# A change to a kernel

A Trainium2 kernel in Tile. Each change is traced through the code before it is run; then its result is given, and at the end why.

## The inputs

From the reference program:

~~~python
D_MODEL = 1024
BATCH = 1
SEQ = 256
DEPTH = 2
HEAD_DIM = 64
QBLK = 128
SPARSE_QCHUNK = 32
NEG_INF = -1e30
EPS = 1e-6
NSA_HEADS = 4
CMP_BLOCK = 32
CMP_STRIDE = 16
CMP_HIDDEN = 256
SEL_BLOCK = 64
SEL_TOPK = 8
NSA_WINDOW = 512
FORCE_BONUS = 1e4
SWA_HEADS = 4
SWA_KV_HEADS = 2
SWA_WINDOW = 128
MOBA_HEADS = 4
MOBA_BLOCK = 256
MOBA_TOPK = 3
MLA_HEADS = 4
MLA_Q_RANK = 384
MLA_KV_RANK = 128
MLA_NOPE = 64
MLA_ROPE = 32
MLA_V = 64
ROPE_THETA = 10000.0
N_BRANCH = 4
BRANCH_WIDTH = 256
N_GROUPS = 4
EXPERTS_PER_GROUP = 8
N_EXPERTS = N_GROUPS * EXPERTS_PER_GROUP
TOPK_IN_GROUP = 2
D_EXPERT = 256
MOE_BLOCK = 128
QK_NSA_Q = 0
QK_NSA_KC = 1
QK_NSA_KS = 2
QK_NSA_KW = 3
QK_SWA_Q = 4
QK_SWA_K = 5
QK_MOBA_Q = 6
QK_MOBA_K = 7
QK_MLA_Q = 8
QK_MLA_K = 9
N_QK = 10
D_IN = sum(IN_SIZES)
kernel_name = 'hybrid_nsa_swa_moba_mla_hmoe_trunk'
_drawn_inputs = setup_inputs
def setup_inputs(seed: int = 0) -> dict:
    key = jax.random.key(seed)
    ks = jax.random.split(key, 24)
    f32 = jnp.float32
    L = DEPTH
    D = D_MODEL
    def nrm(k, shape, fan_in, s=1.0):
        return (s * fan_in ** -0.5) * jax.random.normal(k, shape, f32)
    def gain(k, shape):
        return 1.0 + 0.05 * jax.random.normal(k, shape, f32)
    return {
        'x': jax.random.normal(ks[0], (BATCH, SEQ, D), f32),
        'c': jax.random.normal(ks[1], (BATCH, D), f32),
        'w_ada': nrm(ks[2], (L, D, 6 * D), D, 0.5),
        'b_ada': 0.02 * jax.random.normal(ks[3], (L, 6 * D), f32),
        'norm_gain': gain(ks[4], (L, 2, D)),
        'w_in': nrm(ks[5], (L, D, D_IN), D),
        'qk_gain': gain(ks[6], (L, N_QK, HEAD_DIM)),
        'cmp_pe': 0.02 * jax.random.normal(ks[7], (L, 2, CMP_BLOCK, HEAD_DIM), f32),
        'cmp_w1': nrm(ks[8], (L, 2, CMP_BLOCK * HEAD_DIM, CMP_HIDDEN), CMP_BLOCK * HEAD_DIM),
        'cmp_w2': nrm(ks[9], (L, 2, CMP_HIDDEN, HEAD_DIM), CMP_HIDDEN),
        'swa_sinks': jax.random.normal(ks[10], (L, SWA_HEADS), f32),
        'lat_gain_q': gain(ks[11], (L, MLA_Q_RANK)),
        'lat_gain_kv': gain(ks[12], (L, MLA_KV_RANK)),
        'rope_gain': gain(ks[13], (L, 2, MLA_ROPE)),
        'w_uq': nrm(ks[14], (L, MLA_Q_RANK, MLA_HEADS * (MLA_NOPE + MLA_ROPE)), MLA_Q_RANK),
        'w_ukv': nrm(ks[15], (L, MLA_KV_RANK, MLA_HEADS * (MLA_NOPE + MLA_V)), MLA_KV_RANK),
        'w_branch': nrm(ks[16], (L, N_BRANCH, BRANCH_WIDTH, D), BRANCH_WIDTH),
        'w_out': nrm(ks[17], (L, D, D), D),
        'w_coarse': nrm(ks[18], (L, D, N_GROUPS), D),
        'b_coarse': 0.01 * jax.random.normal(ks[19], (L, N_GROUPS), f32),
        'w_fine': nrm(ks[20], (L, D, N_EXPERTS), D),
        'b_fine': 0.01 * jax.random.normal(ks[21], (L, N_EXPERTS), f32),
        'w13': nrm(ks[22], (L, N_EXPERTS, D, 2 * D_EXPERT), D),
        'w2': nrm(ks[23], (L, N_EXPERTS, D_EXPERT, D), D_EXPERT),
    }
def setup_inputs(seed=0):
    import zlib
    import numpy as np
    out = dict(_drawn_inputs(seed))
    spreads = {}
    factors = {'qk_gain': 5.55,
     'cmp_pe': 8.0,
     'swa_sinks': 14.029,
     'lat_gain_q': 8.0,
     'lat_gain_kv': 6.852,
     'rope_gain': 7.624,
     'b_coarse': 7.047,
     'b_fine': 8.0}
    for name, (base, spread) in spreads.items():
        noise = np.random.default_rng([zlib.crc32(name.encode()), seed]).standard_normal(out[name].shape)
        drawn = base * np.exp(spread * noise) if base else spread * noise
        out[name] = jnp.asarray(drawn.astype(out[name].dtype))
    for name, factor in factors.items():
        out[name] = (out[name] * factor).astype(out[name].dtype)
    return out
~~~

## The kernel

This version passes the check below. Parts that the changes do not touch are left out, as marked.

~~~python
import math
from contextlib import ExitStack
import concourse.bass as bass
import concourse.tile as tile
from concourse import mybir
from concourse.bass import ds
from concourse._compat import with_exitstack
FT = mybir.dt.float32
FR = mybir.dt.float32r
BF = mybir.dt.bfloat16
I32 = mybir.dt.int32
U32 = mybir.dt.uint32
AF = mybir.ActivationFunctionType
OP = mybir.AluOpType
AX = mybir.AxisListType
S, D, DEPTH = 256, 1024, 2
KT = D // 128
EPS = 1e-6
NE, DE = 32, 256
# ... lines 20 to 103 left out
STOP = DEPTH
# ... lines 105 to 167 left out
            sbuf = all(a.tensor.name[:2] not in ("at", "mm") for a in [out] + ins)
# ... lines 169 to 213 left out
def kernel_body(ctx, tc, x_in, c_in, w_ada, b_ada, norm_gain, w_in, qk_gain, cmp_pe, cmp_w1, cmp_w2,
                      swa_sinks, lat_gain_q, lat_gain_kv, rope_gain, w_uq, w_ukv, w_branch, w_out,
                      w_coarse, b_coarse, w_fine, b_fine, w13, w2, consts, out):
    nc = tc.nc
    M = Clock()
    V, A, G, T = (Engine(M, e, g) for e, g in zip("VAGP", (nc.vector, nc.scalar, nc.gpsimd, nc.tensor)))
    SL = _slopes()
    cst = ctx.enter_context(tc.tile_pool(name="cst", bufs=1))
    sb = ctx.enter_context(tc.tile_pool(name="sb", bufs=1))
# ... lines 223 to 231 left out
    def pg(shape, dt=FT):
        return T_("pg", shape, dt)
    def at(shape, dt=FT):
        t = ps.tile(shape, dt, name="at", tag="at", bufs=4)
        M.tile("at", 4, t.tensor.name)
# ... lines 237 to 241 left out
    plan, tiles, free = [], {}, {"ring": NRING, "pg": 0}
    nxt = [0]
    def unit(key, *dmas, tag="ring"):
        plan.append((key, dmas, tag))
    def advance():
        while nxt[0] < len(plan):
            key, dmas, tag = plan[nxt[0]]
            if tag == "any":
                tag = "ring" if free["ring"] or free["pg"] < 2 else "pg"
            m = 2 if tag == "pg" and len(dmas[0]) == 5 else 1
            if free[tag] < m:
                return
            free[tag] -= m
            if tag == "ring":
                t = [T_("ring", [128, 2048])]
            else:
                t = [pg([128, 1024]) for _ in range(m)]
            if len(t) == 1 and len(dmas[0]) == 5:
                dmas = [(0, 2048, dmas[0][2], dmas[0][4])]
            for i, d in enumerate(dmas):
                o0, o1, n, src = d[:4]
                d = t[0][:, o0:o1] if m == 1 else t[i]
                nc.sync.dma_start(d.rearrange("p (k n) -> p k n", n=n) if n else d, src)
            tiles[key] = t[0] if m == 1 else t
            M.t["D"] = max([M.t["D"]] + [M.free(a.tensor.name) for a in t]) + (1.5 if tag == "pg" and m == 1 else 2.9)
            for a in t:
                M.known(a, M.t["D"] + 2.0)
            nxt[0] += 1
    def done(key):
        t = tiles.pop(key)
        if isinstance(t, list):
            free["pg"] += len(t)
        else:
            free["pg" if key[0] == "w2" else "ring"] += 1
        advance()
    def piece(key, c, n):
        t = tiles[key]
        return t[c // 1024][:, c % 1024:c % 1024 + n] if isinstance(t, list) else t[:, c:c + n]
    DIN = w_in.shape[2]
    def two(key, n, src, off, row, tag="any"):
        m = 1024 // n
        whole = dap(src, off, [[row, 128], [128 * row, 2 * m], [1, n]])
        unit(key, *[(0, 1024, n, dap(src, off + i * m * 128 * row, [[row, 128], [128 * row, m], [1, n]]), whole)
                    for i in range(2)], tag=tag)
    def plan_key(key):
        kind, l = key[0], key[1]
        if kind == "ada":
            _, _, g, k = key
            two(key, 1024, w_ada, (l * D + k * 256) * 6 * D + g * 1024, 6 * D, "ring" if g < 2 else "any")
        elif kind == "in":
            _, _, c, hf = key
            c0, n = CH[c] if c < 5 else (GATE0 + (c - 5) * 512, 512)
            if c < 5:
                unit(key, (0, 4 * n, n, dap(w_in, (l * D + hf * 512) * DIN + c0,
                                            [[DIN, 128], [128 * DIN, 4], [1, n]])))
            else:
                two(key, 512, w_in, (l * D + hf * 512) * DIN + c0, DIN)
        elif kind == "cmp":
            _, _, i, hf = key
            unit(key, (0, 2048, 256, dap(cmp_w1, ((l * 2 + i) * 2048 + hf * 1024) * 256,
                                         [[256, 128], [128 * 256, 8], [1, 256]])))
        elif kind == "mla":
            unit(key, (0, 1152, 384, dap(w_uq, l * 384 * 384, [[384, 128], [128 * 384, 3], [1, 384]])),
                 (1152, 1664, None, dap(w_ukv, l * 128 * 512, [[512, 128], [1, 512]])))
        elif kind == "br":
            two(key, 1024, w_branch, (l * 4 + key[2]) * 256 * D, D)
        elif kind == "out":
            _, _, n, hf = key
            two(key, 512, w_out, (l * D + hf * 512) * D + n * 512, D)
        elif kind == "w13":
            _, _, e, hf = key
# ... lines 313 to 319 stand in the diff
                unit(key, *[(512 * r, 512 * (r + m), 512, dap(w2, ((l * NE + e) * DE + r * 128) * D + 512 * k,
                                                              [[D, 128], [128 * D, m], [1, 512]]))
                            for r in range(0, 2, m)], tag="pg")
    X = {}
    K = cst.tile([128, C_TABLES], FT, name="K")
    crow = T_("smb", [8, 128])
    A.dma_start(crow, dap(c_in, 0, [[128, 8], [1, 128]]))
    nc.sync.dma_start(K, consts[:, :C_TABLES])
    prow, cw2 = {}, {}
    def load_rows(l, eng):
        t = prow[l] = T_("smb", [R_N, 128])
        eng.dma_start(t[R_NORM:R_NORM + 16], dap(norm_gain, l * 2 * D, [[128, 16], [1, 128]]))
        eng.dma_start(t[R_QK:R_QK + 10].rearrange("p (a b) -> p a b", a=2),
                      dap(qk_gain, l * 640, [[64, 10], [0, 2], [1, 64]]))
        yield
        eng.dma_start(t[R_LQ:R_LQ + 3], dap(lat_gain_q, l * 384, [[128, 3], [1, 128]]))
        eng.dma_start(t[R_LKV:R_LKV + 1], dap(lat_gain_kv, l * 128, [[128, 1], [1, 128]]))
        yield
        eng.dma_start(t[R_PE:R_PE + 32], dap(cmp_pe, l * 4096, [[128, 32], [1, 128]]))
        yield
        for i in range(2):
            r = R_TWOS + 8 if i else R_B
            eng.dma_start(t[r:r + 16], dap(b_ada, (6 * l + 3 * i) * D, [[128, 16], [1, 128]]))
    wr = cst.tile([128, KT, 40], FT, name="wr")
    G.memset(wr, 0.0)
    rbs = cst.tile([128, DEPTH, 40], FT, name="rbs")
    G.memset(rbs, -1e30)
    rgains = cst.tile([128, DEPTH, 2, 32], FT, name="rgains")
    sinks_ = cst.tile([128, DEPTH, 4], FT, name="sinks")
    tri_f = T_("smb", [128, 128])
    here = set()
    def load_weights(l):
        for j in range(2):
            nc.sync.dma_start(wr[:, j::2, 0:4], dap(w_coarse, (l * D + j) * 4, [[8, 128], [1024, KT // 2], [1, 4]]))
            nc.sync.dma_start(wr[:, j::2, 8:40], dap(w_fine, (l * D + j) * 32, [[64, 128], [8192, KT // 2], [1, 32]]))
    def load_cw2(l):
        cw2[l] = T_("cw2", [128, 2, 2, 64])
        A.dma_start(cw2[l], dap(cmp_w2, l * 2 * 256 * 64, [[64, 128], [16384, 2], [8192, 2], [1, 64]]))
    def load_rest():
        load_cw2(0)
        yield
        A.dma_start(sinks_, dap(swa_sinks, 0, [[0, 128], [4, DEPTH], [1, 4]]))
        A.dma_start(rgains, dap(rope_gain, 0, [[0, 128], [64, DEPTH], [32, 2], [1, 32]]))
        here.add("rest")
        yield
        A.dma_start(rbs[:, :, 0:4], dap(b_coarse, 0, [[0, 128], [4, DEPTH], [1, 4]]))
        A.dma_start(rbs[:, :, 8:40], dap(b_fine, 0, [[0, 128], [32, DEPTH], [1, 32]]))
        yield
        load_weights(0)
        yield
        for _ in load_rows(1, A):
            yield
        A.dma_start(tri_f, consts[:, C_TRI:C_TRI + 128])
    ID = K[:, C_ID:C_ID + 128]
    one = cst.tile([128, 1], FT, name="one")
    V.memset(one, 1.0)
    ones = one.to_broadcast([128, 128])
    prm, prs, mlg, nsink = [], [], [], []
    def params(l):
        p = mmb()[:, 0:R_N]
        T.transpose(p, prow[l], ID[0:R_N, 0:R_N])
        t = cst.tile([128, R_N], FT, name=f"prm{l}")
        V.tensor_copy(t[:, 0:R_TWOS], p[:, 0:R_TWOS])
        p = mmb()[:, 0:2 * R_N].rearrange("p (j r) -> p j r", j=2)
        for j in range(2):
            for h in range(2):
                T.matmul(p[64 * h:64 * h + 64, j], prow[l][:, j::2], ID[0:R_N, 0:R_N], start=True, stop=True)
        for j in range(2):
# ... lines 388 to 434 left out
        A.activation(th, c, AF.Tanh, scale=0.5)
        V.scalar_tensor_tensor(u, th, 1.0, c, op0=OP.add, op1=OP.mult)
        V.tensor_scalar(cs, u, 0.5, None, op0=OP.mult)
    MOD = {}
# ... lines 439 to 447 left out
    PART = ("sh1", "sc1", "g1", "sh2", "sc2", "g2")
# ... lines 449 to 465 left out
    def ada_pe(l, part):
# ... lines 467 to 475 left out
        def evac():
            st["r"] = T_("gt", [128, 512])
            A.activation(st["r"], st["p"], AF.Copy)
# ... lines 479 to 483 left out
        def rows(n):
            if n == 0:
                MOD[l, "g2"] = pg([128, D])
            p = at([128, 512])
            T.matmul(p, strips_b[:, n:n + 1].to_broadcast([128, 128]), st["r"], start=True, stop=True)
            A.activation(MOD[l, "g2"][:, 512 * n:512 * n + 512], p, AF.Copy)
# ... lines 490 to 492 left out
    def ada_v(l, part, pool=False):
        st = {}
        def mul(k, i):
# ... lines 496 to 499 left out
            if pool:
                first = k == i == 0 and part != 2
                A.activation(a if first else w, w, AF.Copy, scale=c)
# ... lines 503 to 511 left out
        def sums():
# ... lines 513 to 517 left out
            A.activation(st["r"], p, AF.Copy)
        def cols():
            put(l, part, strip_columns(st["r"], ID[:, 0:128:64], twos=part > 2))
        def rows():
            for n in range(2):
# ... lines 523 to 525 left out
                A.activation(a, p, AF.Copy, scale=0.5)
# ... lines 527 to 534 left out
    def router_bias(l):
        r = T_("smb", [128, 40])
        def products():
            t = T_("gt", [128, KT, 40])
            V.tensor_tensor(t, wr, MOD[l, "sh2"][:, :, None].to_broadcast([128, KT, 40]), op=OP.mult)
            V.tensor_reduce(r, t.rearrange("p k e -> p e k"), axis=AX.X, op=OP.add)
# ... lines 541 to 545 left out
        return [(None, products, None, 0), (None, total, None, 0)]
# ... lines 547 to 571 left out
    def norm_row():
# ... lines 573 to 576 left out
        A.activation(XT["r"], p[:, 0:256], AF.Copy)
# ... lines 578 to 580 left out
    def split(hi, lo, src, eng=None):
        A.activation(hi, src, AF.Copy)
        (eng or V).tensor_tensor(lo, src, hi, op=OP.subtract)
# ... lines 584 to 609 left out
    def chunk_fin(c):
        lo, n = CH[c]
        def f(p):
            for t in range(2):
                for a, b, to, at_ in DEST:
# ... lines 615 to 625 left out
                    A.activation((VV[to] if to in VV else R[to])[:, t, k:k + j - i], src, AF.Copy)
# ... lines 627 to 630 left out
    def shift_row(l):
# ... lines 632 to 639 left out
        A.activation(r, p, AF.Copy)
        XT["sr"] = r
    def shift_rows():
# ... lines 643 to 645 left out
        A.activation(XT["sr"], p, AF.Copy)
# ... lines 647 to 655 left out
    def unnormed(l, kt):
        hi, lo = (H[i][kt // 4][:, kt % 4] for i in ("uh", "ul"))
        a = MOD[l, "A1"][:, kt:kt + 1]
        A.activation(hi, XT[kt // 2][:, kt % 2], AF.Copy, scale=a)
# ... lines 660 to 665 left out
        A.activation(hi, g, AF.Identity, bias=b)
# ... lines 667 to 709 left out
    def out_units(l):
# ... lines 711 to 728 left out
        def mm(f, k, c0, c1):
            if f == 0 and k == 0:
                st["acc", c0] = [mmb()[:, 0:c1 - c0], mmb()[:, 0:c1 - c0]]
            w = st["w"].pop((f, k, c0))[:, :, 0:c1 - c0]
            hi, lo = st["m", f]
            for t in range(2):
                for j, (a, b) in enumerate(((lo, 0), (hi, 0), (hi, 1))):
                    T.matmul(st["acc", c0][t], a[:, k, 128 * t:128 * t + 128], w[:, b],
                             start=f == 0 and k == 0 and j == 0, stop=f == 1 and k == 3 and j == 2)
            if f == 1 and k == 3:
                residual1(l, c0, c1, st["acc", c0])
# ... lines 740 to 811 left out
    def attend(qf, kf, vf, slopes, table, take, gate=None, sinks=None):
# ... lines 813 to 824 left out
        def s4(i, d):
            s, rc = d["s"], d["rc"]
            for e in range(2):
                for c0, c1, t in ((0, 128, 0), (128, 384, 1)):
                    A.activation(s[:, e, c0:c1], s[:, e, c0:c1], AF.Copy, scale=rc[:, 2 * t + e:2 * t + e + 1])
# ... lines 830 to 837 left out
        def s6(i, d):
            pt = pg([128, 768])
            d["pa"], d["pb"] = pt[:, 0:512].rearrange("p (e c) -> p e c", e=2), pt[:, 512:768].rearrange("p (e c) -> p e c", e=2)
            A.activation(d["pa"], d["p"][0], AF.Copy)
            A.activation(d["pb"], d["p"][1], AF.Copy)
# ... lines 843 to 880 left out
    def g_nsa(l):
# ... lines 882 to 910 left out
        yield [compressed(l, kT2, qT, gg, oa),
               attend(lambda h: half(qT, h), lambda h: half(kT, h, 0), lambda h, k: VV["A"][:, k, 0:64],
                      SL[0], C_DM, lambda i, o: A.activation(ob[:, i], o, AF.Copy), gate=gg[:, 1])]
# ... lines 914 to 916 left out
        def add(i, o):
            V.tensor_tensor(oa[:, i], oa[:, i], o, op=OP.add)
            take(i, oa[:, i])
        yield from attend(lambda h: half(qT, h), lambda h: half(kT, h, 1), lambda h, k: VV["A"][:, k, 64:128],
                          SL[0], C_DM, add, gate=gg[:, 2])
    def compressed(l, kT2, qT, gg, oa):
# ... lines 923 to 945 left out
        A.activation(hs, hid, AF.Copy)
# ... lines 947 to 954 left out
        A.activation(th, p, AF.Tanh, scale=0.5)
        yield
        V.scalar_tensor_tensor(hT, th, 1.0, p, op0=OP.add, op1=OP.mult)
# ... lines 958 to 1006 left out
        V.tensor_tensor(s, s, bc(m), op=OP.subtract)
# ... lines 1008 to 1018 left out
        V.tensor_tensor(s, s, bc(rcc), op=OP.mult)
# ... lines 1020 to 1025 left out
        A.activation(pc, p, AF.Copy)
# ... lines 1027 to 1034 left out
        A.activation(oa, o2, AF.Copy)
# ... lines 1036 to 1069 left out
    def g_mla(l):
# ... lines 1071 to 1106 left out
        for t in range(2):
# ... lines 1108 to 1112 left out
            A.activation(q[:, t], p, AF.Copy)
            A.activation(kv[:, t], p2, AF.Copy)
# ... lines 1115 to 1183 left out
    STEPS0 = {2: "n", 4: "a", 5: "a", 6: "a", 7: "aara01.w2.", 8: "s3.b4.s5.es6.s7.s.s"}
    STEPS1 = {0: "a", 1: "a", 2: "n", 3: "a", 4: "aa", 5: "a", 6: "r", 7: "01.w2.", 8: "s3.b4.s5.es6.s7.s.s"}
    STEPS = (STEPS0, STEPS1)
    STREAMS = "n sb m"
    held = [0]
# ... lines 1189 to 1191 left out
    def ada(l, part):
        how = HOW[l][part]
        return ada_pe(l, part) if how == "p" else ada_v(l, part, how == "g")
    def fill_list(l):
        m, u = out_units(l)
        def rh(q, mm=False):
            f = router_part(l, q)
            if mm:
                f()
            else:
                H["rh", q] = f
        def rm(q):
            H["rh", q]()
        base, projs = [], {}
        for o in ORDER.split():
            if o[0] == "c":
                base += gemm_units(l, int(o[1]), CH[int(o[1])][1], chunk_fin(int(o[1])))
            elif o[0] == "g":
                gemm, projs[o[1:]] = gate_units(l, int(o[1]), int(o[2]))
                base += gemm
            else:
                base += projs[o[1:]]
            if o[0] == "p" and o[2] == "0":
                cut = len(base)
        base.insert(cut + 2, m[0])
        r = [(None, lambda q=q: rh(q), None, 0) for q in range(3)]
        g = [(None, lambda q=q: rm(q), None, 0) for q in range(3)]
        out = u[0][:4] + [m[1]] + u[0][4:] + u[1][:2] + r[0:1] + u[1][2:4] + r[1:2] + u[1][4:8] + g[0:2]
        out += u[2][:4] + r[2:3] + u[2][4:] + g[2:3]
        rbias = router_bias(l)
        if l == 0:
            rest = load_rest()
            side = [(None, lambda: next(rest, None), None, 0)] * LOADN
            side += ada(0, 3) + rbias + ada(0, 2) + ada(0, 4) + [(None, lambda: params(1), None, 0.1)] + ada(1, 1)
            side += [(None, lambda: V.tensor_copy(tri, tri_f), None, 0)]
        else:
            side = ada(1, 4) + ada(1, 3) + rbias + ada(1, 2)
        first = gemm_units(l, 0, CH[0][1], first_fin, ("uh", "ul")) + [(None, lambda: gate_tile(l), None, 0)]
        loads = LOADN if l == 0 else 0
        every = (len(base) * LASTS[l] - SIDE[l]) / (len(side) - loads)
        side = [(len(first) + (int(i * LOADS) if i < loads else SIDE[l] + int(every * (i + 1 - loads))), x_)
                for i, x_ in enumerate(side)]
        extra = {len(first) + CMP_AT: [("cmp", l, k, j) for j in range(2) for k in range(2)],
                 len(first) + MLA_AT: [("mla", l)]}
        base = first + base
        keys, n = [], 0
        for i, x_ in enumerate(base):
            keys.append(x_[2])
            keys += extra.get(i, [])
            while n < len(side) and i + 1 >= side[n][0]:
                keys.append(side[n][1][2])
                n += 1
        keys += [x_[1][2] for x_ in side[n:]] + [x_[2] for x_ in out]
        return base + out, side, len(base) + 6, keys
    P1 = 2
    P2 = 2
    P3 = 4
    P4 = P4_
    SPL_AT = (1, 1)
    ON_POOL = ()
    POOL_SPL = ((), ())
    XRING = 3
    CMP_AT, MLA_AT = 17, 40
    SIDE = (0, 8)
    LASTS = (0.98, 0.98)
    LOADS = 2.0
    LOADN = 8
# ... lines 1259 to 1264 stand in the diff
            if key is not None and key not in seen:
                seen.add(key)
                plan_key(key)
        for k in range(4):
            add(("ada", 0, 1, k))
        for l in range(DEPTH):
            for k in range(2):
                add(("in", l, 0, k))
            for k in range(4):
                add(("ada", l, 0, k))
            for key in (KEYS or {}).get(l) or fills[l][3]:
                add(key)
            for key in fills[l][3]:
                add(key)
            KREC[l] = [k for k in dict.fromkeys(fills[l][3]) if k]
            for k in range(4):
                add(("ada", l, 5, k))
            for p in range(NE // 4):
                for b in range(2):
                    for hf in range(2):
                        for s in range(2):
                            add(("w13", l, expert(p, b, s), hf))
# ... lines 1287 to 1293 stand in the diff
    def mixers(l):
        fill, side, limit, _ = fills[l]
        pos = {"s": 0, "m": 0, "out": 0, "side": 0, "due": 0.0}
        def splits(most=AHEAD, mark=False, one=False):
            while pos["s"] < len(fill) and pos["out"] < min(most, AHEAD):
                s = fill[pos["s"]]
                if s[0] not in (None, "need"):
                    if s[2] not in tiles:
                        break
                    if mark:
                        rec("p")
                    s[0]()
                    pos["out"] += 1
                    pos["s"] += 1
                    if one:
                        return True
                    continue
                pos["s"] += 1
            return False
        def rec(c):
            R_.append(c)
            CUR[0] = (l, len(R_) - 1)
        R_ = REC[l] = []
        def step():
            m = fill[pos["m"]]
            m[1]()
            if m[0] is not None and m[0] != "need":
                pos["out"] -= 1
            pos["m"] += 1
            pos["s"] = max(pos["s"], pos["m"])
        def when():
            if pos["m"] >= limit and pos["side"] < len(side) or pos["m"] >= len(fill):
                return None
            m = fill[pos["m"]]
            if m[0] == "need":
                return 0.0 if m[1]() else None
            if m[0] is None:
                return 0.0 if (m[2] is None or m[2] in tiles) and held[0] <= 3 else None
            return m[4](M) if pos["s"] > pos["m"] else None
        def aside(force):
            if pos["side"] == len(side):
                return False
            at_, u = side[pos["side"]]
            if u[2] is not None and u[2] not in tiles or held[0] > 3:
                return False
            if not force:
                busy, now = max(M.t["V"], M.t["G"]) - M.t["P"], M.t["P"]
                if pos["due"] > now or pos["m"] < at_ - (EARLY if busy < VIDLE else 0) or busy > VBUSY and pos["m"] < at_ + LATE:
                    return False
            M.last = 0.0
            rec("a")
            u[1]()
            pos["due"] = max(pos["due"], M.last + MARG)
            pos["side"] += 1
            return True
        free["pg"] = 0
        R.clear()
        OT.clear()
        M.reset()
        for i, t in enumerate(t for key, t in tiles.items() if key[0] != "w2"):
            M.t["D"] = 2.9 * i - LOADED[l]
            for a in t if isinstance(t, list) else [t]:
                M.known(a, max(0.0, M.t["D"] + 2.0))
        for i in ("uh", "ul"):
            H[i] = [pg([128, 4, 256], FR) for _ in range(2)]
        if not l:
            tables()
        turned_, normed_ = [], []
# ... lines 1362 to 1493 left out
        live = {st[4]: st for st in streams}
# ... lines 1495 to 1574 left out
    def residual1(l, c0, c1, acc):
        if c0 == 0:
            H["ss"] = sm(6)
        for t in range(2):
            m = T_("gt", [128, 512])[:, 0:c1 - c0]
            V.tensor_tensor(m, acc[t], MOD[l, "g1"][:, c0:c1], op=OP.mult)
# ... lines 1581 to 1583 left out
    def router_part(l, q):
# ... lines 1585 to 1589 left out
        for i in range(2):
            kt = 2 * q + i
            if q != 1:
                A.activation(h2[:, kt % 4], p[:, i], AF.Copy, scale=a[:, kt:kt + 1])
# ... lines 1594 to 1600 left out
    rk = cst.tile([128, 2, NE // 2], FT, name="rk")
    W = cst.tile([128, 2, 3, NE // 2], FR, name="W")
    NRt = cst.tile([1, NE // 4 + 1], I32, name="NRt")
# ... lines 1604 to 1652 left out
        V.scalar_tensor_tensor(rk, p, 1.0, oh, op0=OP.add, op1=OP.mult)
# ... lines 1654 to 1661 left out
                V.scalar_tensor_tensor(nr[0:1, 0:8], cm[0:1], float(m * CAP), nr[0:1, 0:8], op0=OP.is_gt, op1=OP.add)
            V.tensor_reduce(nr[0:1, 8:9], nr[0:1, 0:8], axis=AX.X, op=OP.max)
            V.tensor_copy(NRt, nr[0:1])
        def weights():
            V.tensor_reduce(den, ec, axis=AX.X, op=OP.add)
            V.scalar_tensor_tensor(den, e2, 1.0, den, op0=OP.add, op1=OP.mult)
            w3 = w1.rearrange("p (t i) -> p t i", t=2)
            V.reciprocal(w3[:, :, 0], den)
            V.tensor_scalar(w3[:, :, 0], w3[:, :, 0], 0.5, None, op0=OP.mult)
            V.tensor_tensor(w3[:, :, 1], w3[:, :, 0], e2, op=OP.mult)
            for t in range(2):
                V.tensor_tensor(W[:, t, 2].rearrange("p (u s) -> p u s", s=2), *[
                    o12[:, t, i, 0:16].rearrange("p (s u) -> p u s", s=2) for i in range(2)], op=OP.add)
            V.tensor_tensor(o12, o12, w3[:, :, :, None].to_broadcast([128, 2, 2, 32]), op=OP.mult)
            ws = T_("smb", [128, 2, 16])
            for t in range(2):
                V.tensor_reduce(ws[:, t].rearrange("p (u s) -> p u s", s=2), o4[:, t], axis=AX.X, op=OP.add)
            split(W[:, :, 0], W[:, :, 1], ws)
        return most, further, weights
    iota = K[:, C_IOTA:C_IOTA + 64]
    def selection(rks, n):
        page = pg([128, 1024], FR)
        sel = page[:, 0:128 * n].rearrange("p (t e s) -> p t e s", t=2, e=n)
        for t in range(2):
            V.tensor_tensor(sel[:, t], iota[:, None, :].to_broadcast([128, n, 64]),
                            rks[:, t, :, None].to_broadcast([128, n, 64]), op=OP.is_equal)
        return sel, page[:, 512:512 + 128 * n].rearrange("p (i t) -> p i t", t=256)
    def selection_t(sel, st, n):
        p = at([128, n // 2, 256])
        for i in range(n // 2):
            for t in range(2):
                T.transpose(p[:, i, 128 * t:128 * t + 128],
                            sel[:, t, 2 * i:2 * i + 2].rearrange("p e s -> p (e s)").bitcast(FT), ID)
        A.activation(st, p, AF.Copy)
    def slot_weights(sel, ws, n):
        p = at([128, n // 2, 3, 2])
        for i in range(n // 2):
            for t in range(2):
                T.matmul(p[:, i], sel[:, t, 2 * i:2 * i + 2].rearrange("p e s -> p (e s)"),
                         ws[:, t, :, 2 * i:2 * i + 2], start=t == 0, stop=t == 1)
        w, m = sm(n // 2), sm(n)
        m = m.rearrange("p (b i) -> p b i", b=2)
        for e in range(2):
            r = slice(64 * e, 64 * e + 64)
            V.tensor_reduce(w[r], p[r, :, 0:2, e], axis=AX.X, op=OP.add)
            V.tensor_copy(m[r, 0], p[r, :, 2, e])
        V.tensor_scalar(m[:, 1], m[:, 0], -1.0, 1.0, op0=OP.mult, op1=OP.add)
        return w, m
    def gather_bank(l, sel, n, q, xg, eng):
        m = 64 * n
        p = at([128, 2, m])
        for i in range(2):
            kt = 2 * q + i
            c = 0
            for t in range(2):
                for src in (H["hh"], H["hl"]):
                    T.matmul(p[:, i], by_twos(src[t], kt), sel[:, t].rearrange("p e s -> p (e s)"),
                             start=c == 0, stop=c == 3)
                    c += 1
        for i in range(2):
            kt = 2 * q + i
            a, b = MOD[l, "A2"][:, kt:kt + 1], MOD[l, "sh2"][:, kt:kt + 1]
            if eng is V:
                V.tensor_scalar(xg[kt // 4][:, kt % 4], p[:, i], a, b, op0=OP.mult, op1=OP.add)
            else:
                A.activation(xg[kt // 4][:, kt % 4], p[:, i], AF.Identity, bias=b, scale=a)
    def first_half(p, m):
        t = T_("gt", [128, 512])
# ... lines 1730 to 1736 stand in the diff
        g = T_("gt", [128, 2, 256])
        for b in range(2):
            V.scalar_tensor_tensor(g[:, b], th, m[b], t[:, 256:512], op0=OP.mult, op1=OP.mult)
        return g
    def hidden_t(g):
        p = at([128, 2, 2, 128])
        for b in range(2):
# ... lines 1744 to 1750 stand in the diff
        y = pg([128, 2, 512], FR)
        for c in cols:
            V.scalar_tensor_tensor(g[:, c], p[:, c], w, gate[:, c], op0=OP.mult, op1=OP.mult)
        for c in cols:
            split(y[:, 0, c], y[:, 1, c], g[:, c])
        return y
    def scatter(acc, st, y, n, last=False, c=slice(0, 512)):
        for t in range(2):
            for j in range(2):
                T.matmul(acc[t][n][:, c], st[:, 128 * t:128 * t + 128], y[:, j, c], start=False, stop=last and j == 1,
                         skip_group_check=c.start > 0)
    def more_rounds(l, acc):
        tot = nc.values_load(NRt[0:1, 8:9], min_val=0, max_val=3)
        with tc.If(tot > 0):
            with tc.For_i(0, NE // 4) as pi:
                rks = T_("sm", [128, 2, 2])
                V.tensor_copy(rks, rk[:, :, ds(2 * pi, 2)])
                wsl = T_("sm", [128, 2, 3, 2], FR)
                V.tensor_copy(wsl, W[:, :, :, ds(2 * pi, 2)])
                rounds = nc.values_load(NRt[0:1, ds(pi, 1)], min_val=0, max_val=3)
                with tc.For_i(0, rounds):
                    V.tensor_scalar(rks, rks, float(-CAP), None, op0=OP.add)
                    sel, st = selection(rks, 2)
                    selection_t(sel, st, 2)
                    w, m = slot_weights(sel, wsl, 2)
                    xg = [pg([128, 4, 128]) for _ in range(2)]
                    for q in range(4):
                        gather_bank(l, sel, 2, q, xg, V)
                    ms, t1 = [m[:, b] for b in range(2)], None
                    for b in range(2):
                        p = at([128, 512])
                        for k in range(KT):
                            for e in range(2):
                                t = T_("gt", [128, 512])
                                G.dma_start(t, w13[l, ds(pi + (16 * b + 8 * e), 1),
                                                    256 * (k // 2) + k % 2:256 * (k // 2) + 256:2, :]
                                                  .rearrange("a p n -> p (a n)"))
                                T.matmul(p[64 * e:64 * e + 64], xg[k // 4][:, k % 4, 64 * e:64 * e + 64], t, start=k == 0,
                                         stop=k == KT - 1)
                        if b == 0:
                            t1 = first_half(p, ms[0])
                    gT = hidden_t(swiglu(p, t1, ms))
                    for n in range(2):
                        p = at([128, 512])
                        for b in range(2):
                            for k in range(2):
                                for e in range(2):
                                    t = T_("gt", [128, 512])
                                    G.dma_start(t, w2[l, ds(pi + (16 * b + 8 * e), 1), 128 * k:128 * k + 128,
                                                      512 * n:512 * n + 512].rearrange("a p n -> p (a n)"))
                                    T.matmul(p[64 * e:64 * e + 64], gT[:, b, k, 64 * e:64 * e + 64], t,
                                             start=b == 0 and k == 0, stop=b == 1 and k == 1)
                        y = weighted(p, w, MOD[l, "g2"][:, 512 * n:512 * n + 512])
                        for t in range(2):
                            for j in range(2):
                                T.matmul(acc[t][n], st[:, 0, 128 * t:128 * t + 128], y[:, j], start=False, stop=False)
    def experts(l):
        units = ada_pe(l, 5)
        def filler(n):
            for _ in range(n):
                units.pop(0)[1]()
        acc = {}
        def seeds(t):
            acc[t] = [mmb(), mmb()]
            for n in range(2):
                T.matmul(acc[t][n], ID, X[t][:, 512 * n:512 * n + 512], start=True, stop=False)
        filler(1)
# ... lines 1818 to 1822 left out
        def lo(q):
            for t in range(2):
                c = slice(256 * q, 256 * q + 256)
                V.scalar_tensor_tensor(H["hl"][t][:, c], X[t][:, c], rs[:, t:t + 1], H["hh"][t][:, c], op0=OP.mult,
                                       op1=OP.subtract)
        for h in range(2):
            for t in range(2):
                c = slice(512 * h, 512 * h + 512)
                A.activation(H["hh"][t][:, c], X[t][:, c], AF.Copy, scale=rs[:, t:t + 1])
        mm()
        filler(4)
        most, further, weights = route(l, rs, lo)
        seeds(1)
        NP = NE // 4
        SEL, ST, SW, SM, XG = {}, {}, {}, {}, {}
        def prep_sel(q):
            SEL[q], ST[q] = selection(rk[:, :, 4 * q:4 * q + 4], 4)
            XG[q] = [pg([128, 4, 256]) for _ in range(2)]
        def prep_t(q):
            selection_t(SEL[q], ST[q], 4)
            SW[q], SM[q] = slot_weights(SEL[q], W[:, :, :, 4 * q:4 * q + 4], 4)
        def prep_g(q, b, eng=None):
            gather_bank(l, SEL[q], 4, b, XG[q], eng or (V if b % 2 else A))
        def first(p, b):
            q, i = divmod(p, 2)
            h = at([128, 512])
            for k in range(KT):
                for e in range(2):
                    key = "w13", l, expert(p, b, e), k // 4
                    c = 128 * i + 64 * e
                    T.matmul(h[64 * e:64 * e + 64], XG[q][k // 4][:, k % 4, c:c + 64], piece(key, (k % 4) * 512, 512),
                             start=k == 0, stop=k == KT - 1)
                if k % 4 == 3:
                    for e in range(2):
                        done(("w13", l, expert(p, b, e), k // 4))
            return h
        def masks(p):
            return [SM[p // 2][:, b, p % 2:p % 2 + 1] for b in range(2)]
        def second(p, gT):
            ys = [at([128, 512]) for _ in range(2)]
            for b in range(2):
                for n in range(2):
                    for k in range(2):
                        for e in range(2):
                            w = tiles[("w2", l, expert(p, b, e), k)]
                            T.matmul(ys[n][64 * e:64 * e + 64], gT[:, b, k, 64 * e:64 * e + 64],
                                     w[:, 512 * n:512 * n + 512], start=b == 0 and k == 0, stop=b == 1 and k == 1)
                    if b:
                        ys[n] = weighted(ys[n], SW[p // 2][:, p % 2:p % 2 + 1], MOD[l, "g2"][:, 512 * n:512 * n + 512])
                for k in range(2):
                    for e in range(2):
                        done(("w2", l, expert(p, b, e), k))
            return ys
        halves = slice(0, 256), slice(256, 512)
        def residual2(n, c):
            d = slice(512 * n + c.start, 512 * n + c.stop)
            V.tensor_copy(X[0][:, d], acc[0][n][:, c])
            A.activation(X[1][:, d], acc[1][n][:, c], AF.Copy)
            if l == DEPTH - 1:
                for t, eng in enumerate((nc.sync, A)):
                    eng.dma_start(dap(out, t * 128 * D + d.start, [[D, 128], [1, d.stop - d.start]]), X[t][:, d])
        def second_last(p, gT):
            i = p % 2
            st, w, g2 = ST[p // 2][:, i], SW[p // 2][:, i:i + 1], MOD[l, "g2"]
            for t in range(2):
                X[t] = pg([128, D])
            y = [at([128, 512]) for _ in range(2)]
            def products(n, b):
                for k in range(2):
                    for e in range(2):
                        c = tiles[("w2", l, expert(p, b, e), n)]
                        T.matmul(y[n][64 * e:64 * e + 64], gT[:, b, k, 64 * e:64 * e + 64], c[:, 512 * k:512 * k + 512],
                                 start=b == 0 and k == 0, stop=b == 1 and k == 1)
                for e in range(2):
                    done(("w2", l, expert(p, b, e), n))
            products(0, 0)
# ... lines 1899 to 1908 stand in the diff
                scatter(acc, st, y1, 1, True, c)
                residual2(1, c)
                if l + 1 < DEPTH:
                    q = 2 + c.start // 256
                    XT[q] = transpose_bank(X, q)
        prep_sel(0)
        most()
        for i in range(1, 4):
            lo(i)
        free["pg"] += P4[l]
        advance()
        for b in range(4):
            prep_g(0, b, V if b > 1 else A)
        further()
        weights()
        ys = None
        for p in range(NP):
            q, i = divmod(p, 2)
            nxt = q + 1 < NP // 2
            if nxt and i == 0:
                prep_sel(q + 1)
# ... lines 1930 to 1939 stand in the diff
            h = first_half(h, masks(p)[0])
            g = swiglu(first(p, 1), h, masks(p))
            if p == 0:
                filler(2)
            if p:
                for n in range(2):
                    scatter(acc, ST[(p - 1) // 2][:, (p - 1) % 2], ys[n], n)
            if nxt:
                prep_g(q + 1, 3 * i)
            gT = hidden_t(g)
            if nxt and i == 0:
                prep_g(q + 1, 1)
# ... lines 1952 to 1961 stand in the diff
    for i in range(NRING):
        free["ring"] += 1
        advance()
        if i == XRING:
            for t in range(2):
                X[t] = pg([128, D])
                nc.sync.dma_start(X[t], dap(x_in, t * 128 * D, [[D, 128], [1, D]]))
        if i:
            next(rows, None)
            next(rows, None)
    silu_c()
    for k, u in enumerate(ada_pe(0, 1)):
        if k == 4:
            params(0)
        u[1]()
    turn(0)
    turn(1)
    for l in range(STOP):
        mixers(l)
        experts(l)
_INS = ['x', 'c', 'w_ada', 'b_ada', 'norm_gain', 'w_in', 'qk_gain', 'cmp_pe', 'cmp_w1', 'cmp_w2', 'swa_sinks',
        'lat_gain_q', 'lat_gain_kv', 'rope_gain', 'w_uq', 'w_ukv', 'w_branch', 'w_out', 'w_coarse', 'b_coarse',
        'w_fine', 'b_fine', 'w13', 'w2']
_OUT = ((1, S, D), 'float32')
def kernel(**inputs):
    import numpy as _np
    import concourse.bacc as _bacc
    import concourse.tile as _tile
    from concourse import mybir as _mybir
    from concourse.bass_utils import run_bass_kernel_spmd as _run
    nc = _bacc.Bacc("TRN2", target_bir_lowering=False, num_devices=1)
    arrays, args = {}, []
    for name in _INS:
        a = _np.ascontiguousarray(inputs[name])
        arrays[f"in_{name}_dram"] = a
        args.append(nc.dram_tensor(f"in_{name}_dram", a.shape, _mybir.dt.from_np(a.dtype), kind="ExternalInput").ap())
    k = shape_constants()
    arrays["in_consts_dram"] = k
    args.append(nc.dram_tensor("in_consts_dram", k.shape, _mybir.dt.from_np(k.dtype), kind="ExternalInput").ap())
    args.append(nc.dram_tensor("out_0_dram", _OUT[0], _mybir.dt.from_np(_np.dtype(_OUT[1])),
                               kind="ExternalOutput").ap())
    with _tile.TileContext(nc) as tc:
        kernel_body(tc, *args)
    r = _run(nc, [arrays], core_ids=[0])
    return r.results[0]["out_0_dram"]
~~~

## The check

Each version is built for the chip and then run in the instruction-level simulator with its race detector on. The run must end, and the outputs must be finite and agree with the reference within bounds. A version can fail by a data race, a semaphore race, a deadlock, NaN or inf, wrong values, a read of memory that it has not written, or a refusal by the build. The simulator fills memory that was never written with NaN and refuses most reads of bytes that still belong to an earlier tile. Tile gives a tile its slot at its first write; tiles of one tag take their slots in the order in which the code first writes them, while other ready work may be reordered; a deadlock over slots is found when the kernel is built. The race detector takes semaphore waits and drains, with what follows from them, as order. Queue order serves between TensorE's matmuls and transposes, except in the row-tile case below; on another engine it does not order a compute instruction's write after an earlier compute instruction's read, whatever the distance. It also counts as data races, when nothing orders them, two engines on one PSUM bank and 32-partition quadrant, reads included; two matmuls from different row tiles of one tiling mode into one bank and quadrant; and two Pool instructions in which different Q7 cores both read or both write the same 16 partitions, the cores being counted from each operand's start partition. A wait on an engine's compute instruction covers its earlier compute instructions. Most reads of SBUF or PSUM bytes last written under another tensor's name are refused, padding included.

## Change 1, to the kernel above

~~~diff
--- before.py
+++ after.py
@@ -313,7 +313,7 @@
             two(key, 1024, w13, ((l * NE + e) * D + hf * 512) * 512, 1024)
         else:
             _, _, e, k = key
-            if e % 8 < NE // 4 - 1:
+            if e % 8 < LAST:
                 unit(key, (0, 1024, None, dap(w2, ((l * NE + e) * DE + k * 128) * D, [[D, 128], [1, D]])), tag="pg")
             else:
                 m = 1 if k and e >= 16 else 2
@@ -1259,6 +1259,7 @@
     fills = [fill_list(l) for l in range(DEPTH)]
     def expert(p, b, s):
         return p + 16 * b + 8 * s
+    LAST = NE // 4 - 1
     def plan_all():
         seen = set()
         def add(key):
@@ -1287,7 +1288,7 @@
                 for i in range(2):
                     for j in range(2):
                         for s in range(2):
-                            add(("w2", l, expert(p, i, s), j) if p < NE // 4 - 1 else ("w2", l, expert(p, j, s), i))
+                            add(("w2", l, expert(p, i, s), j) if p < LAST else ("w2", l, expert(p, j, s), i))
     def tables():
         H["tab"] = pg([128, 1024])
         A.dma_start(H["tab"][:, 0:C_TRI - C_TABLES], consts[:, C_TABLES:C_TRI])
@@ -1730,7 +1731,8 @@
         A.activation(t, p, AF.Copy, scale=m)
         return t
     def swiglu(p, t, m):
-        V.scalar_tensor_tensor(t, p, m[1], t, op0=OP.mult, op1=OP.add)
+        for c in (slice(0, 256), slice(256, 512)):
+            V.scalar_tensor_tensor(t[:, c], p[:, c], m[1], t[:, c], op0=OP.mult, op1=OP.add)
         th = T_("gt", [128, 256])
         A.activation(th, t[:, 0:256], AF.Tanh, scale=0.5)
         V.scalar_tensor_tensor(th, th, 1.0, t[:, 0:256], op0=OP.add, op1=OP.mult)
@@ -1744,7 +1746,8 @@
             for k in range(2):
                 T.transpose(p[:, b, k], g[:, b, 128 * k:128 * k + 128], ID)
         t = T_("gt", [128, 2, 2, 128])
-        A.activation(t, p, AF.Copy)
+        for b in range(2):
+            A.activation(t[:, b], p[:, b], AF.Copy)
         return t
     def weighted(p, w, gate, cols=(slice(0, 512),)):
         g = T_("gt", [128, 512])
@@ -1899,10 +1902,11 @@
             products(0, 1)
             y0 = weighted(y[0], w, g2[:, 0:512])
             products(1, 0)
+            products(1, 1)
+            y1 = weighted(y[1], w, g2[:, 512:1024], halves)
+            more_rounds(l, acc)
             scatter(acc, st, y0, 0, True)
             residual2(0, slice(0, 512))
-            products(1, 1)
-            y1 = weighted(y[1], w, g2[:, 512:1024], halves)
             if l + 1 < DEPTH:
                 turn(0)
             for c in halves:
@@ -1930,10 +1934,8 @@
             if l + 1 < DEPTH and p == 2:
                 load_weights(l + 1)
                 load_cw2(l + 1)
-            if p == NP - 1:
-                if l + 1 < DEPTH:
-                    tables()
-                more_rounds(l, acc)
+            if l + 1 < DEPTH and p == NP - 1:
+                tables()
             h = first(p, 0)
             if p == 0:
                 prep_t(0)
@@ -1952,10 +1954,9 @@
                 prep_g(q + 1, 2)
             elif nxt:
                 prep_t(q + 1)
-            if p < NP - 1:
+            if p < LAST:
                 ys = second(p, gT)
-            else:
-                second_last(p, gT)
+        second_last(LAST, gT)
     plan_all()
     rows = load_rows(0, nc.sync)
     free["ring"] -= NRING
~~~

### Trace

1. The diff, hunk by hunk.
 - `plan_key`: `NE // 4 - 1` becomes `LAST` in the choice of w2 unit layout.
 - `LAST = NE // 4 - 1` is added in the kernel's body, after `fills`.
 - `plan_all`: same replacement for the order of w2 keys.
 - `swiglu`: one [128,512] VectorE instruction becomes two of 256 columns, from an `at` bank into a `gt` tile.
 - `hidden_t`: one ScalarE copy of [128,2,2,128] becomes two of [128,2,128], from one `at` bank into one `gt` tile.
 - `second_last`: `products(1, 1)` and `y1` move before `scatter(acc, st, y0, 0, True)`, and `more_rounds(l, acc)` is placed between them.
 - The expert loop: `more_rounds` is removed from the head of trip 7, and `tables()` stays.
 - Loop tail: `second_last(LAST, gT)` is called after the loop.

2. `LAST`. It is 32 // 4 - 1 = 7. `plan_key` and `plan_all` are closures, and `plan_all()` is called after the assignment. The printed `fill_list` neither reads `LAST` nor calls `plan_key`. With `expert(p, b, s)` = p + 16b + 8s, e % 8 is p, so trips 0 to 6 use the whole-row layout and trip 7 the column layout, as before. The w2 key order for p = 7 is (n=0,b=0), (0,1), (1,0), (1,1). `second_last` consumes in just that order, so `tiles[...]` finds each key. This closes on `products(0, 0)` through `products(1, 1)`.

3. Loop structure. Trip 7 has p = 7 and q, i = 3, 1, so `nxt` is false. It runs `tables()` for l = 0, `first`, `swiglu`, the scatters of trip 6, and `gT = hidden_t(g)`. Then `p < LAST` is false and the loop ends. `gT` still names trip 7's tile when `second_last(LAST, gT)` runs, and inside it `i = p % 2` gives 1. Nothing else stands between. Trips 0 and 3 still reach `ys = second(p, gT)`.

4. `swiglu`. `t` is fully written by `A.activation(t, p, AF.Copy, scale=m)`. The halves 0:256 and 256:512 cover all 512 columns, each in place over equal ranges. One tensor input is in PSUM (`p`) and the other in SBUF (`t`), so the one-PSUM-tensor-input limit of the Trainium skill's PSUM page is met. `m[1]` is [128,1]: in `more_rounds`, `sm(2)` viewed as b=2, i=1 gives `m[:, b]` of one column. The Tanh reads `t[:, 0:256]`, a cross-engine dependency on the first half. The final product reads `t[:, 256:512]` written by VectorE itself. Both are tile accesses recorded in the dependency history. The matmuls into `p` all precede both reads in code.

5. `hidden_t`. `p` is 2·2·128·4 = 2048 bytes, one bank. Question: can ScalarE read `p[:, 0]` while TensorE still transposes into `p[:, 1]`? The Trainium skill's PSUM page makes any two engines on one bank and quadrant a collision, disjoint columns included. In code order all four transposes come before both copies, and Tile serializes same-bank pairs of two engines within a tensor, not by bytes. The first copy therefore waits for the b = 1 transposes too. Output `t[:, b]` for b = 0, 1 covers the whole tile before `gT[:, b, k, ...]` is read.

6. `y1` moved ahead. `y[1]` gets `products(1, 0)` with start at k = 0 and `products(1, 1)` with stop at k = 1. `weighted` then reads it. For e = 0 and e = 1 the outputs are partitions 0-63 and 64-127, separate quadrants, so one start does not clear the other's bits. The order inside each group is unchanged. `y[0]` and `y[1]` are separate `at` tiles. `halves` fills columns 0:512 of `y1`, in both its hi and lo parts.

7. Accumulation in `acc`. Seeds use start=True; scatters of p = 0 to 6 use start=False, stop=False. `more_rounds` adds with start=False, stop=False, now after the trip 6 scatters rather than before. `scatter(acc, st, y0, 0, True)` follows it and stops. For n = 1 the halves also come after. The sum contains the same terms, and no read of `acc` occurs before: `residual2(0, ...)` stands after `more_rounds`. Only rounding order changes.

8. What `more_rounds` reads at its new place. `rk`, `W` and `NRt` are `cst` tiles written by `route`. `H["hh"]` and `H["hl"]` are read in `gather_bank`; trip 7 and the moved lines do not rewrite them (`tables()` writes `H["tab"]` only). `MOD[l, "A2"]`, `MOD[l, "sh2"]` and `MOD[l, "g2"]` are not rebound in between. `X[t] = pg([128, D])` rebinds X earlier, but `more_rounds` never reads X, and the seeds already took the old one. `turn(0)`, whose body is left out, comes after.

9. PSUM slots. `acc` holds four `mmb` tiles. The `at` tag has four slots. At the new place `h`, the transpose bank and both `y` banks have had their last reader in code, since `y0` and `y1` are already evacuated. The loop body takes one `at` tile at a time. No `at` tile lives across the block.

10. Pages. Question: does holding `hh` and `hl` longer starve the `pg` tag, and does `X[t] = pg(...)` before the block hold two slots? A slot comes at first write, and X is first written in `residual2`, after the block. If `hh` and `hl` are four pages (their allocation is left out), the comparison at the innermost loop, apart from the budgeted weight pages, is:
 - Before: hh/hl 4, `ys` of trip 6 2, SEL[3] 1, XG[3] 2, g2 1, tab 1, loop 4 = 15.
 - After: hh/hl 4, y0/y1 2, SEL[3] 1, g2 1, tab 1, loop 4 = 13.
 XG[3] has its last reader in `first(7, 1)`. hh/hl count equally on both sides, so their exact number does not matter.

11. Budgeted pages. Each `done` of a w2 piece frees a page of the budget and calls `advance`. The sequence of `done` calls is identical, so `free` takes the same values and the same tags are chosen. The prefetch DMAs now come before the block in code. They need slots whose last readers are matmuls of `first`, also before the block, so no cycle runs through the block. y0 and y1 are first written before it: outside pages are then 4+2+1+1+1 = 9, still under the 15 above. After the block X takes two pages, while hh and hl have been released.

12. `sm` and `gt`. Previously `SW[3]` and `SM[3]` lived across the block. Now both have had their last reader, in `weighted` and `swiglu`. The `gt` tile `gT` ends with `products(1, 1)`. The block's demand meets fewer live tiles of these tags.

13. Races around the block. y0 and y1 are written by VectorE and ScalarE through `split` before the block and read by TensorE after it; Tile places the waits. In `residual2` VectorE reads `acc[0][n]` and ScalarE `acc[1][n]`, different tiles and banks. The GpSimd weight DMAs fill fresh `gt` tiles each trip, and their text is unchanged.

14. Weighing. No fault appeared. The riskiest accesses are the `gather_bank` reads of `H["hh"]` and `H["hl"]` after pages y0 and y1 are taken, closed by the count of 13 against 15. Next is the split PSUM copy in `hidden_t`, closed by all transposes preceding both copies under bank-level tracking. The remaining doubt lies in the left-out helpers and pool sizes. The forecast is a pass.

Verdict before the run: it passes the check (chance of passing: 88 in 100).

### Result

The version passed the check.

## Why change 1 passed

A near version deadlocked:

~~~text
DeadlockException: Deadlock detected!
Tile pg_3619 (needed by I-3575, BassTileConditionalBlock from kernel.py::1767) is waiting for a slot of tag 'pg' (without tag= or offset=, a tile's tag is its name) of pool 'sb' (bufs=29); only 25 of that tag's slots are held (by pg_3062, pg_3063, pg_3064, pg_3065, pg_3142, pg_3217, pg_3220, pg_3221, pg_3318, pg_3402, pg_3403, pg_3406, pg_3407, pg_3448, pg_3458, pg_3460, pg_3525, pg_3527, pg_3529, pg_3531, pg_3538, pg_3547, pg_3551, pg_3557, pg_3558), but this control-flow block can't start until as many are free as its body uses.
If the tiles on a line above must be live at the same time, raise bufs= for their tag or give some of them another tag.
[cut]
~~~

From that version to this one:

~~~diff
--- before.py
+++ after.py
@@ -1904,6 +1904,7 @@
             products(1, 0)
             products(1, 1)
+            y1 = weighted(y[1], w, g2[:, 512:1024], halves)
+            more_rounds(l, acc)
             scatter(acc, st, y0, 0, True)
-            y1 = weighted(y[1], w, g2[:, 512:1024], halves)
             residual2(0, slice(0, 512))
             if l + 1 < DEPTH:
@@ -1929,6 +1930,4 @@
             q, i = divmod(p, 2)
             nxt = q + 1 < NP // 2
-            if p == 2:
-                more_rounds(l, acc)
             if nxt and i == 0:
                 prep_sel(q + 1)
~~~

The place most likely to break is the slot demand of the `tc.If` block in `more_rounds`. As the message puts it, this control-flow block can't start until as many `pg` slots are free as its body uses, here the pages that the body itself requests.

The printed body asks for five `pg` tiles: one in `selection`, two in `xg`, and one `y` for each of the two `n`.

The near version calls the block under `if p == 2:`. Its message shows 25 of 29 slots held, so four were free, and four were too few. At that point the `ys` of trip 1, `XG[1]`, `SEL[0]` and `SEL[1]` all have readers after the block. So do `hh` and `hl`, because `prep_g` for q = 2 and 3 is still to come, and any weight pages already loaded for later pairs. Work after the block cannot release them before the block starts. How the 25 divide is not printed.

The passing version calls `more_rounds(l, acc)` after `products(1, 1)` and `y1 = weighted(...)`. By then `XG[3]`, the earlier `ys` and every w2 piece of the layer have had their last reader. Of the named pages apart from the weight pages, only `y0`, `y1`, `SEL[3]` and perhaps `tab` cross the block; `hh`, `hl` and `g2` have their last readers inside it, so they too are held when it starts. The accumulation also stays correct, since the closing `scatter(..., True)` and `residual2` come later.

On a chip. No chip run of this version is shown, and a pass in the simulator leaves that open.

The trace in hindsight. The forecast was right. Step 10 decided it, by comparing the pages alive across the block in its two places.

Step 10 is false in "loop 4": the printed body requests 1 + 2 + 2 = 5 pages, and the message shows that four free slots do not suffice. Its totals 15 and 13 become 16 and 14.

Step 11 compares unlike counts in "still under the 15": its 9 counts outside pages only, and the matching earlier number is 11, which 9 is also under.

Step 14 repeats "13 against 15", rightly 14 against 16. The margin of two survives.

Steps 10 and 11 rest on left-out allocations of `hh` and `hl` and on the unprinted `P4_`. The pass settles the doubts about pool sizes and about the split copies in `hidden_t` for the simulator.

To carry over. When a control-flow block is moved in a Tile kernel, count every page its body requests, and set that against the slots whose last readers come in or after the block, prefetched weight pages included.
